# A change to a kernel

A Trainium2 kernel in raw Bass. Each change is traced through the code before it is run; then its result is given, and at the end why.

## The inputs

From the reference program:

~~~python
D_MODEL = 1024
BATCH = 1
SEQ = 512
DEPTH = 2
DEC_BATCH = 8
DEC_SEQ = 1
PAST_LEN = 256
PAGE_SIZE = 128
N_PAGES = PAST_LEN // PAGE_SIZE
HEAD_DIM = 64
W_A = D_MODEL // 2
W_B = D_MODEL - W_A
H_A = W_A // HEAD_DIM
H_B = W_B // HEAD_DIM
H_IDX = 4
D_IDX = 64
TOPK_MAX = 256
D_FF = 4 * D_MODEL
ROPE_THETA = 10000.0
EPS = 1e-6
Q_BLOCK = 128
RET_CHUNK = 128
COL_SIZES = (W_A, W_A, W_A, H_IDX * D_IDX, D_IDX, H_IDX, W_B, W_B, W_B, W_B)
N_IN = sum(COL_SIZES)
kernel_name = "hymba_dsa_retention_decoder_step"
F32 = jnp.float32
_drawn_inputs = setup_inputs
def setup_inputs(seed: int = 0) -> dict:
    key = jax.random.key(seed)
    ks = jax.random.split(key, 20)
    used = DEC_BATCH * N_PAGES
    n_pool = used + max(1, used // 4)
    nrm = jax.random.normal
    def gain(k, shape):
        return 1.0 + 0.05 * nrm(k, shape, F32)
    page_table = jax.random.permutation(ks[0], n_pool)[:used].reshape(DEC_BATCH, N_PAGES).astype(jnp.int32)
    return {
        "x_prompt": nrm(ks[1], (BATCH, SEQ, D_MODEL), F32),
        "x_sample": nrm(ks[2], (DEC_BATCH, DEC_SEQ, D_MODEL), F32),
        "cache_k": nrm(ks[3], (DEPTH, n_pool, PAGE_SIZE, H_A, HEAD_DIM), F32),
        "cache_v": nrm(ks[4], (DEPTH, n_pool, PAGE_SIZE, H_A, HEAD_DIM), F32),
        "cache_kidx": nrm(ks[5], (DEPTH, n_pool, PAGE_SIZE, D_IDX), F32),
        "state_ret": nrm(ks[6], (DEPTH, DEC_BATCH, H_B, HEAD_DIM, HEAD_DIM), F32),
        "page_table": page_table,
        "w_in": nrm(ks[7], (DEPTH, D_MODEL, N_IN), F32) * D_MODEL ** -0.5,
        "w_out": nrm(ks[8], (DEPTH, D_MODEL, D_MODEL), F32) * D_MODEL ** -0.5,
        "g_ret": gain(ks[9], (DEPTH, W_B)),
        "g_mix_pre": gain(ks[10], (DEPTH, D_MODEL)),
        "g_mix_post": gain(ks[11], (DEPTH, D_MODEL)),
        "g_ffn_pre": gain(ks[12], (DEPTH, D_MODEL)),
        "g_ffn_post": gain(ks[13], (DEPTH, D_MODEL)),
        "w_up": nrm(ks[14], (DEPTH, D_MODEL, D_FF), F32) * D_MODEL ** -0.5,
        "w_down": nrm(ks[15], (DEPTH, D_FF, D_MODEL), F32) * D_FF ** -0.5,
    }
def setup_inputs(seed=0):
    import zlib
    import numpy as np
    out = dict(_drawn_inputs(seed))
    spreads = {}
    factors = {}
    for name, (base, spread) in spreads.items():
        noise = np.random.default_rng([zlib.crc32(name.encode()), seed]).standard_normal(out[name].shape)
        drawn = base * np.exp(spread * noise) if base else spread * noise
        out[name] = __import__('jax').numpy.asarray(drawn.astype(out[name].dtype))
    for name, factor in factors.items():
        out[name] = (out[name] * factor).astype(out[name].dtype)
    return out
~~~

## The kernel

This version passes the check below. Parts that the changes do not touch are left out, as marked.

~~~python
import numpy as np
import concourse.bass as bass
from concourse import mybir
from contextlib import ExitStack
F32 = mybir.dt.float32
I32 = mybir.dt.int32
ALU = mybir.AluOpType
ACT = mybir.ActivationFunctionType
AX_X = mybir.AxisListType.X
D = 1024
DEPTH = 2
SEQ = 512
NB = 8
# ... lines 14 to 17 left out
HD = 64
# ... lines 19 to 21 left out
P = 128
KD = D // P
TOK = SEQ + NB
HALVES = (slice(0, SEQ // 2), slice(SEQ // 2, TOK))
WIDE = TOK - SEQ // 2
NT = SEQ // P
TILES = NT + 1
TOPK_P = min(256, SEQ // 4)
TOPK_S = min(256, L // 4)
W = 512
# ... lines 32 to 36 left out
U_PROJ, U_OUT, U_HALF, U_UP = 16, 4, 4, 8
U_FFN = U_PROJ + U_OUT + U_HALF
UNITS = U_FFN + 4 * U_UP
# ... lines 40 to 42 left out
BLOCKED = (4, 5, 6)
# ... lines 44 to 53 left out
def token_cols(t):
    return slice(t * P, t * P + rows(t))
# ... lines 56 to 60 left out
def tile_order(c):
    return [NT] + list(range(NT)) if c == CHUNKS - 1 else list(range(TILES))
def parts_of(c):
    return len(BLOCKS) if c in BLOCKED else TILES
def done_base(c):
    return sum(parts_of(m) for m in range(c))
def read_base(c):
    return sum(1 if m in BLOCKED else TILES for m in range(c))
def bank_of(c, i):
    n = done_base(c) + i
    return (0, 1, 2, 3, 5)[n] if n < TILES else n % 2
ATT_BLOCKS = [(4, 6), (4, 7)] + [(5, i) for i in range(len(BLOCKS))] + [(6, i) for i in range(len(BLOCKS))]
GATE_ORDER = [NT, 2, 3, 0, 1]
def block_cost(c, i):
    if c in BLOCKED:
# ... lines 76 to 103 left out
EARLY = 8
# ... lines 105 to 143 left out
def adds_up(q):
    return STAGES[q][0:2] == ("down", 1)
def down_ready(q, which):
    p = STAGES[q][2]
    if p < 2:
        return 4 * p + ("11", "22", "21", "12").index(which) + 1
    return 9 + ("11", "21", "22", "12").index(which) // 2 * 4 + {"11": 2 * p - 4, "21": 2 * p - 3, "22": p - 2, "12": p}[which]
PER_LAYER = dict(
# ... lines 152 to 158 stand in the diff
    ssc_read=1, sbias_ready=1, smx_ready=2, sp_ready=2, om_ready=2, att_read=32, p_ready=32, gate_ready=5,
    kbd_ready=4, attm_ready=8, sbd_ready=4, qtd_ready=3, o_read=5, gvar_ready=5, b_ready=5, sret_ready=1, sopart=1,
    rstd_ready=6, x_ready=32, hn_ready=16, ht_ready=16, u2_ready=24, u3_ready=24, c22_ready=24, c21_ready=24,
    c12_ready=24, ft_ready=64, c11_dve=4, dn_ready=16, knew_done=8, gain_ready=5, osq_ready=5,
    pads_ready=2, sq_used=54, s_ready=96, kidx_in=256, gains_in=32, state_in=16, out_ki=32, out_k=32, out_v=32,
    out_r=48, bounce=64, bounce_o=16, w_slot0=208, w_slot1=208, w_slot2=224, w_slot3=224, c_slot0=128, c_slot1=128,
    c_slot2=128, c_slot3=128)
def item_bank(n):
# ... lines 167 to 183 left out
def build(nc, x, w_idx, w_all, gains, g_first, g_ret, cache_k, cache_v, cache_ki, state, pages, tab_cos, tab_sin,
# ... lines 185 to 187 left out
    with ctx:
# ... lines 189 to 194 left out
        BIG = 4 * TILES * W + 3 * 4 * SEQ
        FFT, SUM_AT, SUM_SET = (KD + FT) * TOK, BIG + 2368, 1024
        arena = sb("arena", [P, BIG + CSLOTS * 4 * L + 3 * W + 256 + 384 + 512])
# ... lines 198 to 209 left out
        kT = part(4 * SEQ, n=SEQ)
        zr = [part(TILES * W, n=W) for _ in range(2)]
        v_tok = part(TILES * W, n=W)
        gate = part(TILES * W, n=W)
        qT = part(4 * SEQ, n=SEQ)
# ... lines 215 to 221 left out
        wi = sb("wi", [P, TILES, NI])
# ... lines 223 to 251 left out
        gn_mu = sb("gn_mu", [P, TILES, NH]); gn_var = sb("gn_var", [P, TILES, NH])
# ... lines 253 to 259 left out
        std_tok = sb("std_tok", [P, TILES])
        rtok = sb("rtok", [P, 3, TILES])
# ... lines 262 to 277 left out
        qr = sb("qr", [P, 32]); kr = sb("kr", [P, 32]); vr = sb("vr", [P, HD])
        op = sb("op", [P, HD]); op2 = caches[0:NB, 2048:3072].rearrange("p (h j e) -> p h j e", h=NH, j=2); o_s = s_sb[1][0:NB]
        gcol = sb("gcol", [P, 4, KD]); gfirst = sb("gfirst", [P, KD]); gret = sb("gret", [P, W])
        cosT = sb("cosT", [P, TILES, HD]); sinT = sb("sinT", [P, TILES, HD])
# ... lines 282 to 317 left out
        proj_done = sem("proj_done")
        proj_read = sem("proj_read")
# ... lines 320 to 326 left out
        proj_c21 = sem("proj_c21")
        proj_scaled = sem("proj_scaled")
        in_sums = sem("in_sums")
        chunk_sums = sem("chunk_sums")
        rope_done = sem("rope_done")
        tr_mm = sem("tr_mm")
        tr_read = sem("tr_read")
        ts_mm = sem("ts_mm")
        ts_read = sem("ts_read")
        dot_mm = sem("dot_mm")
        dot_read = sem("dot_read")
        comb_done = sem("comb_done")
        sdot_mm = sem("sdot_mm")
        srelu_done = sem("srelu_done")
# ... lines 341 to 362 left out
        p_ready = sem("p_ready")
# ... lines 364 to 367 left out
        sig_ready = sem("sig_ready")
# ... lines 369 to 378 left out
        kbd_ready = sem("kbd_ready")
        bounce = sem("bounce")
# ... lines 381 to 430 left out
        def block_read(c, i):
            if c in BLOCKED and BLOCKS[i]:
                taken = {1: proj_p1, 2: proj_c11, 6: proj_u2, 5: proj_p5, 7: proj_u3, 3: proj_c12, 4: proj_c21}[BLOCKS[i]]
                return taken, BLOCKED.index(c) + 1
            return proj_read, read_base(c) + (1 if c in BLOCKED else i + 1)
        def bank_taken(c, i):
            n = done_base(c) + i
            if n < TILES:
                return None
            if n < TILES + 2:
                return proj_read, 2
# ... lines 442 to 446 left out
        def tokens_of(c):
            return {4: zr[1], 5: zr[0], 6: gate}[c]
# ... lines 449 to 455 left out
        def past(s):
            return now[0] * per_layer.get(s.num, 0)
# ... lines 458 to 487 left out
        def _(sp):
            for n in range(len(X_CUTS) - 1):
                k = slice(X_CUTS[n], X_CUTS[n + 1])
                sp.dma_start(x_feat[:, k, :], x[:, k, :]).then_inc(x_in[n], 16)
                if n < len(W_CUTS) - 1:
                    u, cols = W_CUTS[n] // 4, slice(W_CUTS[n] % 4 * W_IDX, (W_CUTS[n] % 4 + W_CUTS[n + 1] - W_CUTS[n]) * W_IDX)
                    sp.dma_start(wring[u][:, cols], w_idx[0, u, :, cols]).then_inc(first_w[n], 16)
            sp.dma_start(pg[:], pages).then_inc(pages_in, 16)
            sp.wait_ge(pages_in, 16)
            page = [sp.value_load(pg[0:1, i:i + 1], min_val=0, max_val=cache_k.shape[1] - 1) for i in range(NB * NPAGES)]
            for l in range(DEPTH):
# ... lines 499 to 501 left out
                def unit(u):
                    if u >= SLOTS:
                        sm, v = unit_used(u - SLOTS)
                        sp.wait_ge(sm, past(sm) + v)
                    elif l:
                        sp.wait_ge(st_mm, past(st_mm) - PER_LAYER["st_mm"] + unit_used(UNITS - SLOTS + u)[1])
                    if U_PROJ + U_OUT <= u < U_FFN:
                        first = U_PROJ + U_OUT + 2 * (u - U_PROJ - U_OUT) - 2
                        src = w_all[l:l + 1, first:first + 2, :, 0:UNIT // 2].rearrange("a b p n -> p (a b) n")
                        dst = wring[u % SLOTS][:].rearrange("p (i n) -> p i n", i=2)
                    else:
                        at = u - 2 if u < U_FFN else u - 2 - U_HALF
                        src, dst = w_all[l:l + 1, at:at + 1].rearrange("a b p n -> (a b p) n"), wring[u % SLOTS][:]
                    sp.dma_start(dst, src).then_inc(w_slot[u % SLOTS], 16)
                def cache_tile(i):
                    if i >= CSLOTS:
                        sp.wait_ge(cache_used, past(cache_used) + i - CSLOTS + 1)
                    c, b = cring[i % CSLOTS], i % NB
                    for j in range(NPAGES):
# ... lines 521 to 527 left out
                        sp.dma_start(dst, src).then_inc(c_slot[i % CSLOTS], 16)
                if l:
                    for u in range(2):
                        sp.wait_ge(st_mm, past(st_mm) - PER_LAYER["st_mm"] + unit_used(UNITS - SLOTS + u)[1])
                        sp.dma_start(wring[u][:, 0:4 * W_IDX], w_idx[l, u]).then_inc(next_w[u], 16)
                for u in range(2, 4):
                    unit(u)
                for b in range(NB):
                    for j in range(NPAGES):
                        src = cache_ki[l:l + 1, bass.ds(page[b * NPAGES + j], 1)].rearrange("a b d k -> (a b d) k")
                        sp.dma_start(kit[:, b, j * PAGE:(j + 1) * PAGE], src).then_inc(kidx_in, 16)
                if l:
                    sp.wait_ge(h_ready, past(h_ready))
                sp.dma_start(gcol[:], layer(gains, "a p k n -> (a p) k n")).then_inc(gains_in, 16)
                sp.dma_start(gret[:], g_ret[l:l + 1].to_broadcast([P, W])).then_inc(gains_in, 16)
                for u in range(4, 8):
                    unit(u)
                for i in range(CSLOTS):
                    cache_tile(i)
                for u in range(8, 10):
                    unit(u)
                for i in range(CSLOTS, NB + CSLOTS):
                    cache_tile(i)
                for u in range(10, 12):
                    unit(u)
                for i in range(NB + CSLOTS, 2 * NB):
# ... lines 554 to 560 stand in the diff
                sp.dma_start(y[:, k:k + 4, HALVES[0]], x_feat[:, k:k + 4, HALVES[0]]).then_inc(y_out, 16)
            for k0, k1 in ((0, 4), (4, 6), (6, KD)):
                sp.wait_ge(y_read, k1)
                sp.dma_start(y[:, k0:k1, HALVES[1]], x_feat[:, k0:k1, HALVES[1]]).then_inc(y_out, 16)
            sp.wait_ge(y_out, 80)
        @block.tensor
        def _(pe):
            mm = nc.tensor.matmul
# ... lines 569 to 590 left out
            def token_sums(h):
                for t in ((0, 1), (2, 3))[h]:
                    last = mm(ps[:, 6 + h, t:t + 1], ssum[:, token_cols(t)], ones[:, 0:1], start=True, stop=True)
                for q4 in range(0, P if h else 0, 32):
                    last = mm(ps[q4:q4 + NB, 6 + h, NT:TILES], ssum[:, SEQ:TOK], ones[:, 0:1], start=True, stop=True)
# ... lines 596 to 639 left out
                            between(i, k)
                    last.then_inc(proj_done, 1)
                    between(i, KD - 1)
            def project_blocks(c, between):
                q = BLOCKED.index(c)
                for i, n in enumerate(BLOCKS):
                    if i < 2:
                        unit_here(2 * c + i)
# ... lines 648 to 664 stand in the diff
                        if n == 0:
                            last = sample_tile(c, i, k)
                        else:
                            a = {1: chunk_block(c, "11"), 2: chunk_block(c, "12"), 3: chunk_block(c, "12"),
                                 4: chunk_block(c, "22"), 5: cs1, 6: cs2, 7: chunk_block(c, "21")}[n][:, j, :]
                            b = {1: h_feat[:, j, low], 2: h_feat[:, 4 + j, low], 3: h_feat[:, 4 + j, high], 4: in4[:, j, low],
                                 5: (last_in1 if c == 6 else in1)[:, j, low], 6: in2[:, j, low], 7: in3[:, j, low]}[n]
                            last = mm(product_bank(c, n)[:, t, :], b, a, start=(opens(n) and k == 0), stop=(j == 3),
# ... lines 673 to 677 left out
            def transpose_group(z, c0, c1):
                g = counts.get(tr_mm.num, 0) - past(tr_mm)
                if g >= 2:
                    pe.wait_ge(tr_read, past(tr_read) + g - 1)
# ... lines 682 to 701 left out
            def beside_q(i, k):
                if (i, k) == (0, KD - 1):
# ... lines 704 to 706 left out
                    pe.wait_ge(rope_done, past(rope_done) + TILES)
                    for c0, c1 in [(0, P), (P, 2 * P), (2 * P, 2 * P + HD)]:
                        transpose_group(zr[0], c0, c1)
                    transpose_sample(zr[0], heads)
                if 1 <= i <= 3 and k % 4 == 1:
                    j = 4 * (i - 1) + k // 2
                    b, h = 1 + j // NI, j % NI
                    if j == 0:
                        pe.wait_ge(tr_read, past(tr_read) + 3)
                    else:
                        pe.wait_ge(dot_read, past(dot_read) + j)
                    for e in range(2):
                        rr = slice(e * HD, (e + 1) * HD)
                        mm(ps[:, 4 + e, 0:(b + 1) * P], qiT[rr, h // 2, b * P:(b + 1) * P], kdup[rr, 0:b + 1, :],
                           start=True, stop=True).then_inc(dot_mm, 1)
                if (i, k) == (3, KD - 1):
                    pe.wait_ge(kidx_in, past(kidx_in) + 16 * NB * NPAGES)
                    pe.wait_ge(ts_read, past(ts_read) + 1)
# ... lines 725 to 728 left out
            def beside_k(i, k):
# ... lines 730 to 734 left out
                if (i, k) == (0, KD - 1):
                    pe.wait_ge(wm_ready, past(wm_ready) + 1)
                    pe.wait_ge(srelu_done, past(srelu_done) + 1)
# ... lines 738 to 740 left out
                if (i, k) == (1, KD - 1):
                    pe.wait_ge(rope_done, past(rope_done) + 2 * TILES)
                    pe.wait_ge(dot_read, past(dot_read) + 3 * NI)
                    transpose_group(zr[1], *pairs[0])
                    transpose_group(zr[1], *pairs[1])
                    transpose_sample(zr[1], pairs)
                if (i, k) in ((2, 1), (2, 3)):
                    transpose_group(zr[1], *pairs[2 + k // 2])
            def beside_v(i, k):
                if (i, k) == (1, KD - 1):
                    pe.wait_ge(rope_done, past(rope_done) + 3 * TILES)
                    pe.wait_ge(ts_read, past(ts_read) + 2)
                    transpose_group(zr[0], *pairs[0])
                    transpose_group(zr[0], *pairs[1])
                    transpose_sample(zr[0], pairs)
                if (i, k) in ((2, 1), (2, 3)):
                    transpose_group(zr[0], *pairs[2 + k // 2])
# ... lines 758 to 774 left out
            def attend(i):
                if i >= 5 and i % 2:
# ... lines 777 to 783 left out
                    for m in range(b + 1):
                        for e in range(2):
                            last = mm(ps[e * HD:(e + 1) * HD, 6 + b % 2, (h // 2) * P:(h // 2 + 1) * P],
                                      v_tok[:, m, (h + e) * HD:(h + e + 1) * HD], pt_sb[e][:, m * P:(m + 1) * P],
# ... lines 788 to 790 left out
                if i < NT * NH and i % 2 == 0:
                    b, h = divmod(i, NH)
                    if i == 0:
                        pe.wait_ge(tr_read, past(tr_read) + 11)
                    else:
                        pe.wait_ge(att_read, past(att_read) + i)
                    for e in range(2):
                        rr = slice(e * HD, (e + 1) * HD)
                        mm(ps[:, 4 + e, 0:(b + 1) * P], qT[rr, h // 2, b * P:(b + 1) * P], kT[rr, h // 2, 0:(b + 1) * P],
# ... lines 800 to 814 left out
            def beside_qb(i, k):
                if (i, k) == (0, 3):
                    sample_scores(1)
                if (i, k) == (1, 5):
                    pe.wait_ge(ssc_read, past(ssc_read) + 1)
                    pe.wait_ge(ts_read, past(ts_read) + 3)
                    pe.wait_ge(proj_read, past(proj_read) + read_base(4))
                    for g in range(2):
                        last = mm(ps[:, 6 + g, 0:W], exps[:, g, :], v_tok[0:NB, NT, :], start=True, stop=True)
# ... lines 824 to 855 left out
            def chunk_scores(c):
                if c:
                    pe.wait_ge(attm_ready, past(attm_ready) + 2 * c)
                for h in range(4):
                    for e in range(2):
                        rr = slice(e * HD, (e + 1) * HD)
                        last = mm(ps[:, 4 + e, h * P:(h + 1) * P], kT[rr, h, c * P:(c + 1) * P],
                                  qT[rr, h, c * P:(c + 1) * P], start=True, stop=True)
                        if h == 3:
                            last.then_inc(ra_mm, 1)
            def chunk_state(c):
                pe.wait_ge(proj_read, past(proj_read) + read_base(7) + c + 2)
# ... lines 868 to 872 left out
                for h in range(4):
                    last = mm(ps[:, 2, h * P:(h + 1) * P], kbd[:, c, h * P:(h + 1) * P],
                              v_tok[:, c, h * P:(h + 1) * P], start=True, stop=True)
                last.then_inc(su_mm, 1)
            def chunk_output(c):
# ... lines 878 to 884 left out
                for h in range(4):
                    if c:
                        mm(ps[:, 6 + c % 2, h * P:(h + 1) * P], qTd[:, h, :], s_bd[:, h, :], start=True, stop=False)
                    for e in (2 * h, 2 * h + 1):
                        last = mm(ps[:, 6 + c % 2, e * HD:(e + 1) * HD], attm[:, e, :], v_tok[:, c, e * HD:(e + 1) * HD],
                                  start=(c == 0), stop=(c == 0 or e % 2 == 1))
                last.then_inc(o_mm, 1)
            def chunk_turn(t):
# ... lines 893 to 896 left out
                for h in range(4):
                    last = nc.tensor.transpose(ps[:, 3, h * r:(h + 1) * r], zr[1][0:r, t, h * P:(h + 1) * P], idn[0:r, 0:r])
                last.then_inc(bt_mm, 1)
            def beside_vb(i, k):
                if i == 0 and k % 2:
                    if k == 1:
                        pe.wait_ge(rope_done, past(rope_done) + 5 * TILES)
                        pe.wait_ge(att_read, past(att_read) + NT * NH)
                    transpose_group(zr[1], *pairs[k // 2])
                if i == 1 and k < 4:
                    transpose_group(zr[0], *pairs[k])
                if (i, k) == (1, 5):
                    pe.wait_ge(tr_read, past(tr_read) + 19)
# ... lines 910 to 929 left out
            hi_low = slice(hi.start, hi.start + SEQ // 2)
# ... lines 931 to 955 left out
            def product(q, n):
# ... lines 957 to 975 left out
                ahead = early_block if q < EARLY else block_at
                a = {1: ahead(q, "11"), 2: ahead(q, "12"), 3: block_at(q, "12"), 4: block_at(q, "22"),
# ... lines 978 to 984 left out
            for l in range(DEPTH):
# ... lines 986 to 996 left out
                for n in range(2 * KD):
                    if n == 0:
                        pe.wait_ge(as_read, past(as_read) + 1)
                        pe.wait_ge(bt_read, past(bt_read) + 2)
                        pe.wait_ge(proj_read, past(proj_read) + read_base(CHUNKS))
                    if n == KD:
                        pe.wait_ge(bt_read, past(bt_read) + TILES)
# ... lines 1004 to 1039 left out
        def _(act):
# ... lines 1041 to 1082 left out
            def token_roots(h):
# ... lines 1084 to 1086 left out
                else:
                    nc.scalar.activation(std_tok[:, 2:NT], ps[:, 7, 2:NT], ACT.Sqrt, bias=eps[:]).then_inc(tok_std, 1)
                    for q4 in range(0, P, 32):
                        rr = slice(q4, q4 + NB)
                        nc.scalar.activation(std_tok[rr, NT:TILES], ps[rr, 7, NT:TILES], ACT.Sqrt, bias=eps[rr]).then_inc(tok_std, 1)
# ... lines 1092 to 1102 left out
            def evacuate(c, i):
                t = NT if c in BLOCKED else tile_order(c)[i]
# ... lines 1105 to 1108 left out
                if c in (3, 7):
                    dst, sc = v_tok[0:r, t, :], 0
                elif c in BLOCKED:
                    dst, sc = tokens_of(c)[0:r, t, :], (1 if c == 5 else 0)
                else:
                    m = c * TILES + t
                    if m >= 3:
                        act.wait_ge(rope_done, past(rope_done) + m - 2)
                    dst, sc = raw[m % 3][0:r, 0:(W if c else W_IDX - NI)], 0
                pieces = sample_cols(c) if t == NT else [(0, W if c else W_IDX)]
                for g, (c0, c1) in enumerate(pieces):
                    rr, end = slice(32 * g, 32 * g + r), (W if c else W_IDX - NI)
# ... lines 1121 to 1125 left out
                    done = proj_read if g == len(pieces) - 1 else act_step
# ... lines 1127 to 1129 left out
            def gate_sigmoid(n):
                t = GATE_ORDER[n]
                r = rows(t)
                e = gate_tmp[t][0:r]
                act.wait_ge(proj_done, past(proj_done) + product_at(6, 7))
                nc.scalar.activation(e, gate[0:r, t, :], ACT.Sigmoid).then_inc(sig_ready, 1)
                act.wait_ge(sig_ready, up(sig_ready))
# ... lines 1137 to 1157 left out
            def scale_quad(c, which, summed):
                act.wait_ge(summed, past(summed) + BLOCKED.index(c) + 1)
                scaled(c, which, quad_of(c, which), proj_scaled)
            def ahead(c, i):
                if c > 4 and i == 1:
                    take_p1(c)
                if c > 4 and i == 2:
                    evacuate(c, 1)
                if c > 4 and i == 3:
                    take_first(c)
                if c > 4 and i == 5:
                    take_p5(c)
            def beside(c, i, s):
# ... lines 1171 to 1174 left out
                if (c, i, s) == (5, 1, 0):
# ... lines 1176 to 1178 left out
                    scale_quad(4, "21", proj_c21)
# ... lines 1180 to 1183 left out
                if (c, i, s) == (6, 0, 1):
                    scale_quad(5, "21", proj_c21)
# ... lines 1186 to 1189 left out
                if (c, i, s) == (6, 7, 2):
                    gate_sigmoid(0)
            def take_groups(dsts):
                for d in dsts:
                    act.wait_ge(tr_mm, counts.get(tr_read.num, 0) + 1)
                    src = ps[:, 4 + (counts.get(tr_read.num, 0) - past(tr_read)) % 2, :]
                    if d is kdup:
                        keys = src[0:HD].rearrange("p (b n) -> p b n", n=P)
                        nc.scalar.activation(kdup[0:HD], keys, ACT.Copy).then_inc(act_step, 1)
                        act.wait_ge(act_step, up(act_step))
                        nc.scalar.activation(kdup[HD:P], keys, ACT.Copy).then_inc(tr_read, 1)
                        act.wait_ge(tr_read, up(tr_read))
                    else:
                        nc.scalar.activation(d, src, ACT.Copy).then_inc(tr_read, 1)
                        act.wait_ge(tr_read, up(tr_read))
# ... lines 1205 to 1276 left out
            for l in range(DEPTH):
# ... lines 1278 to 1283 left out
                for i in range(2, TILES):
                    evacuate(0, i)
                evacuate(1, 0)
                take_groups([qiT[:, 0, :], qiT[:, 1, :], kdup])
# ... lines 1288 to 1290 left out
                nc.scalar.activation(kit[:, :, PAST], ps[0:HD, 7, NI * NB:(NI + 1) * NB], ACT.Copy).then_inc(ts_read, 1)
                act.wait_ge(ts_read, up(ts_read))
                act.dma_start(ki_out[bass.ds(l, 1)].rearrange("a (t p) n -> p (a t) n", p=P), zr[0][:, 0:NT, NI * HD:(NI + 1) * HD]).then_inc(out_ki, 16)
                act.dma_start(kis_out[bass.ds(l, 1)].rearrange("a p n -> (a p) n"), zr[0][0:NB, NT, NI * HD:(NI + 1) * HD]).then_inc(out_ki, 16)
                for j in range(3 * NI):
# ... lines 1296 to 1299 left out
                    nc.scalar.activation(s_sb[j % 2][:, 0:(b + 1) * P], ps[:, 4 + j % 2, 0:(b + 1) * P], ACT.Relu).then_inc(dot_read, 1)
                    act.wait_ge(dot_read, up(dot_read))
# ... lines 1302 to 1304 left out
                nc.scalar.activation(rs[:], ps[:, 2:4, 0:L], ACT.Relu).then_inc(srelu_done, 1)
                act.wait_ge(srelu_done, up(srelu_done))
# ... lines 1307 to 1312 left out
                take_groups([qT[:, h, :] for h in range(4)])
# ... lines 1314 to 1317 left out
                nc.scalar.activation(qs[HD:P, :, 1:104:34], q_s[HD:P], ACT.Copy).then_inc(ts_read, 1)
                act.wait_ge(ts_read, up(ts_read))
                for i in range(2, TILES):
# ... lines 1321 to 1323 left out
                take_groups([kT[:, h, :] for h in range(4)])
                act.wait_ge(ts_mm, past(ts_mm) + 3)
                nc.scalar.activation(kTs[:], ps[:, 7, 0:4 * NB].rearrange("p (h b) -> p h b", b=NB), ACT.Copy).then_inc(ts_read, 1)
                act.wait_ge(ts_read, up(ts_read))
                act.dma_start(k_out[bass.ds(l, 1)].rearrange("a (t p) n -> p (a t) n", p=P), zr[0][:, 0:NT, :]).then_inc(out_k, 16)
                act.dma_start(ks_out[bass.ds(l, 1)].rearrange("a p n -> (a p) n"), zr[0][0:NB, NT, :]).then_inc(out_k, 16)
# ... lines 1330 to 1337 left out
                act.dma_start(v_out[bass.ds(l, 1)].rearrange("a (t p) n -> p (a t) n", p=P), v_tok[:, 0:NT, :]).then_inc(out_v, 16)
                act.dma_start(vs_out[bass.ds(l, 1)].rearrange("a p n -> (a p) n"), v_tok[0:NB, NT, :]).then_inc(out_v, 16)
# ... lines 1340 to 1348 left out
                take_first(4)
                take_p5(4)
                for c, i in ATT_BLOCKS:
                    steps = head_steps(c, i)
                    ahead(c, i)
                    for s, (slot, step) in enumerate(steps):
                        attend(step)
# ... lines 1356 to 1376 stand in the diff
                evacuate(7, 3)
                turned(0)
                gn_root(1)
                evacuate(7, 4)
                turned(1)
                act.wait_ge(sopart, past(sopart) + 1)
                act.dma_start(op2[:].rearrange("b h j e -> b (h j) e"), op[:]).then_inc(bounce_o, 16)
# ... lines 1384 to 1387 left out
                act.wait_ge(bounce, past(bounce) + 64)
# ... lines 1389 to 1514 left out
        def _(dve):
# ... lines 1516 to 1536 left out
            def rope(c, i):
                nh = NH if c else NI + 1
                t, r = i, rows(i)
                if c in BLOCKED:
                    if t < NT:
                        dve.wait_ge(proj_scaled, past(proj_scaled) + 3 * BLOCKED.index(c) + (3 if t < 2 else 2))
                    else:
                        dve.wait_ge(proj_read, past(proj_read) + read_base(c) + 1)
                    z = tokens_of(c)
                    src = z[0:r, t, :]
                else:
                    dve.wait_ge(proj_read, past(proj_read) + read_base(c) + t + 1)
                    z = zr[c % 2]
                    src = raw[(c * TILES + t) % 3][0:r, 0:nh * HD]
                a = src.rearrange("p (h d) -> p h d", d=HD)
                zt = z[0:r, t, 0:nh * HD]
                t2 = rope_tmp[0:r, 0:nh * HD].rearrange("p (h d) -> p h d", d=HD)
                cs = cosT[0:r, t:t + 1, :].to_broadcast([r, nh, HD])
                sn = sinT[0:r, t:t + 1, :].to_broadcast([r, nh, HD])
                v.tensor_tensor(t2[:, :, 0:32], a[:, :, 32:64], sn[:, :, 0:32], ALU.mult).then_inc(dve_step, 1)
                dve.wait_ge(dve_step, up(dve_step))
                v.tensor_tensor(t2[:, :, 32:64], a[:, :, 0:32], sn[:, :, 32:64], ALU.mult).then_inc(dve_step, 1)
                dve.wait_ge(dve_step, up(dve_step))
                v.tensor_tensor(zt.rearrange("p (h d) -> p h d", d=HD), a, cs, ALU.mult).then_inc(dve_step, 1)
                dve.wait_ge(dve_step, up(dve_step))
                v.tensor_tensor(zt, zt, rope_tmp[0:r, 0:nh * HD], ALU.add).then_inc(rope_done, 1)
                dve.wait_ge(rope_done, up(rope_done))
            def chunk_u2(c):
                dve.wait_ge(proj_p1, past(proj_p1) + BLOCKED.index(c) + 1)
                dve.wait_ge(proj_done, past(proj_done) + product_at(c, 6))
                v.tensor_tensor(quad_of(c, "12"), product_bank(c, 6), quad_of(c, "21"), ALU.add).then_inc(proj_u2, 1)
                dve.wait_ge(proj_u2, up(proj_u2))
            def chunk_u3(c):
                dve.wait_ge(proj_done, past(proj_done) + product_at(c, 7))
                v.tensor_tensor(quad_of(c, "21"), product_bank(c, 7), quad_of(c, "21"), ALU.add).then_inc(proj_u3, 1)
                dve.wait_ge(proj_u3, up(proj_u3))
            def chunk_c22(c):
                dve.wait_ge(proj_p5, past(proj_p5) + BLOCKED.index(c) + 1)
                v.tensor_tensor(quad_of(c, "22"), quad_of(c, "22"), quad_of(c, "21"), ALU.add).then_inc(proj_c22, 1)
                dve.wait_ge(proj_c22, up(proj_c22))
            def chunk_c12(c):
                dve.wait_ge(proj_done, past(proj_done) + product_at(c, 3))
                v.tensor_tensor(quad_of(c, "12"), product_bank(c, 3), quad_of(c, "12"), ALU.add).then_inc(proj_c12, 1)
                dve.wait_ge(proj_c12, up(proj_c12))
            def chunk_c21(c):
                dve.wait_ge(proj_done, past(proj_done) + product_at(c, 4))
                v.tensor_tensor(quad_of(c, "21"), quad_of(c, "21"), product_bank(c, 4), ALU.subtract).then_inc(proj_c21, 1)
                dve.wait_ge(proj_c21, up(proj_c21))
            def combine(j):
                b, h = 1 + j // NI, j % NI
                dve.wait_ge(dot_read, past(dot_read) + j + 1)
# ... lines 1588 to 1628 left out
                    dve.wait_ge(p_ready, up(p_ready))
            def gate_mult(n):
                t = GATE_ORDER[n]
                r = rows(t)
                dve.wait_ge(sig_ready, past(sig_ready) + n + 1)
                dve.wait_ge(gain_ready, past(gain_ready) + n + 1)
                v.tensor_tensor(gate[0:r, t, :], gate[0:r, t, :], gate_tmp[t][0:r], ALU.mult).then_inc(gate_ready, 1)
                dve.wait_ge(gate_ready, up(gate_ready))
# ... lines 1637 to 1642 stand in the diff
            stv = st[:].rearrange("p (d e) -> p d e", e=HD)
            def sample_state(q):
                d8 = slice(8 * q, 8 * q + 8)
                tv = rt[0][:].rearrange("p (d e) -> p d e", e=HD)
                if q == 0:
                    dve.wait_ge(bounce, past(bounce) + 64)
                    dve.wait_ge(state_in, past(state_in) + 16)
                v.tensor_tensor(tv, kr[:, d8].rearrange("p (d o) -> p d o", o=1).to_broadcast([P, 8, HD]),
                                vr[:].rearrange("p (o e) -> p o e", o=1).to_broadcast([P, 8, HD]), ALU.mult).then_inc(dve_step, 1)
# ... lines 1652 to 1656 left out
                v.tensor_tensor(tv, stv[:, d8, :], qr[:, d8].rearrange("p (d o) -> p d o", o=1).to_broadcast([P, 8, HD]), ALU.mult).then_inc(dve_step, 1)
# ... lines 1658 to 1673 left out
            def next_state(c):
# ... lines 1675 to 1677 left out
                for e in range(2):
                    rr, cc = slice(HD * e, HD * e + HD), slice(HD * e, HD * e + HD)
# ... lines 1680 to 1689 left out
                if c < NT - 1:
                    v.tensor_tensor(qTd[:], qT[:, :, (c + 1) * P:(c + 2) * P], qdec[:], ALU.mult).then_inc(qtd_ready, 1)
                    dve.wait_ge(qtd_ready, up(qtd_ready))
            oc = zr[1]
# ... lines 1694 to 1729 left out
            hi_low = slice(hi.start, hi.start + SEQ // 2)
# ... lines 1731 to 1810 left out
            def token_scales(h):
                dve.wait_ge(tok_std, past(tok_std) + (6 if h else 1))
                ts = slice(2, TILES) if h else slice(0, 2)
# ... lines 1814 to 1817 left out
                v.tensor_scalar(rtok[:, 2, ts], rtok[:, 0, ts], NI ** -0.5 * HD ** -0.5, None, ALU.mult).then_inc(rtok_ready, 1)
                dve.wait_ge(rtok_ready, up(rtok_ready))
            def own_values(g):
                dve.wait_ge(cache_used, past(cache_used) + NB + 4 * g + 4)
                dve.wait_ge(vrep_ready, past(vrep_ready) + g + 1)
                v.scalar_tensor_tensor(vrep[:, g, :], vrep[:, g, :], ps_s[:, g, PAST:L], ps[:, 2 + g, :],
                                       ALU.mult, ALU.add).then_inc(dve_step, 1)
                dve.wait_ge(dve_step, up(dve_step))
# ... lines 1826 to 1879 stand in the diff
                now[0] = l
                if l == 0:
                    token_scales(0)
                    token_scales(1)
                    dve.wait_ge(tabs_in, 32)
                rope(0, 0)
                rope(0, 1)
                if l:
                    token_scales(1)
                for i in range(2, TILES):
                    rope(0, i)
                if l == 0:
                    dve.wait_ge(const_in, 16 * CONSTS)
                wv = wi[0:NB, NT:TILES, :]
# ... lines 1894 to 1897 left out
                rope(1, 0)
                for j in range(3 * NI):
                    combine(j)
                    if j % 4 == 3:
                        rope(1, 1 + j // 4)
                rope(1, 4)
# ... lines 1904 to 1907 left out
                rope(2, 0)
                select_top(sc[1], top8[:], TOPK_P // 8 - 6)
                block_mask(1)
                rope(2, 1)
# ... lines 1912 to 1917 left out
                rope(2, 2)
                select_top(sc[2], top8[:], 3)
                rope(2, 3)
                select_top(sc[2], top8[:], 3)
                rope(2, 4)
# ... lines 1923 to 1935 left out
                    dve.wait_ge(dve_step, up(dve_step))
                    v.tensor_scalar(ps_s[:, g, :], ps_s[:, g, :], ris[:, g:g + 1], None, ALU.mult).then_inc(sp_ready, 1)
                    dve.wait_ge(sp_ready, up(sp_ready))
                select_top(sc[3], top8[:], 4)
                chunk_u2(4)
                select_top(sc[3], top8[:], TOPK_P // 8 - 15)
                block_mask(3)
# ... lines 1943 to 1961 stand in the diff
                    centre(c)
                    if c < NT - 1:
                        decay_scores(c + 1)
                    variance(c)
                    if c < 2:
                        sample_state(c + 2)
                    if c == 3:
# ... lines 1969 to 2051 left out
        def _(pool):
            pool.wait_ge(zeroed, 1)
            counts, up = counter()
            def centred_squares(t):
# ... lines 2056 to 2059 left out
                nc.gpsimd.tensor_tensor(osq[0:r], zr[1][0:r, t, :], zr[1][0:r, t, :], ALU.mult).then_inc(osq_ready, 1)
# ... lines 2061 to 2085 left out
            def input_sum(n):
                low, high = slice(0, 2 * P), slice(2 * P, SEQ)
                if n == 1:
                    if now[0]:
                        pool.wait_ge(h_ready, past(h_ready))
                    else:
                        pool.wait_ge(first_h, KD)
                if n == 4:
                    pool.wait_ge(rope_done, past(rope_done) + 3 * TILES)
                b11, b12 = h_feat[:, 0:4, low], h_feat[:, 0:4, high]
                b21, b22 = h_feat[:, 4:8, low], h_feat[:, 4:8, high]
                if n == 5:
# ... lines 2098 to 2104 stand in the diff
                q = BLOCKED.index(c)
                if n == 1:
                    for u in (2 * c, 2 * c + 1):
                        pool.wait_ge(w_slot[u % SLOTS], past(w_slot[u % SLOTS]) + 16 * (u // SLOTS + (u % SLOTS >= 2)))
                    if q:
                        pool.wait_ge(proj_done, past(proj_done) + product_at(BLOCKED[q - 1], 5))
                    else:
                        pool.wait_ge(dot_mm, past(dot_mm) + 3 * NI)
                if n == 3:
                    pool.wait_ge(proj_done, past(proj_done) + product_at(c, 0))
                if n == 4:
                    pool.wait_ge(proj_done, past(proj_done) + product_at(c, 2))
# ... lines 2117 to 2123 stand in the diff
                sum_pair(q, 1)
                sum_pair(q, 2)
                sum_pair(q, 3)
            def last_sum(q):
                sum_pair(q, 4)
            for l in range(DEPTH):
                now[0] = l
                pool.wait_ge(ts_read, past(ts_read) + 3)
# ... lines 2132 to 2151 left out
                for n, t in enumerate(GATE_ORDER):
                    r = rows(t)
                    pool.wait_ge(sig_ready, past(sig_ready) + n + 1)
# ... lines 2155 to 2188 left out
def constants():
# ... lines 2190 to 2192 left out
    pos = np.zeros((P, TILES), f)
# ... lines 2194 to 2275 left out
~~~

## The check

Each version is built for the chip and then run in the instruction-level simulator with its race detector on. The run must end, and the outputs must be finite and agree with the reference within bounds. A version can fail by a data race, a semaphore race, a deadlock, NaN or inf, wrong values, a read of memory that it has not written, or a refusal by the build. The simulator fills memory that was never written with NaN and refuses most reads of bytes that still belong to an earlier tile. The race detector takes semaphore waits and drains, with what follows from them, as order. Queue order serves between TensorE's matmuls and transposes, except in the row-tile case below; on another engine it does not order a compute instruction's write after an earlier compute instruction's read, whatever the distance. It also counts as data races, when nothing orders them, two engines on one PSUM bank and 32-partition quadrant, reads included; two matmuls from different row tiles of one tiling mode into one bank and quadrant; and two Pool instructions in which different Q7 cores both read or both write the same 16 partitions, the cores being counted from each operand's start partition. A wait on an engine's compute instruction covers its earlier compute instructions. Most reads of SBUF or PSUM bytes last written under another tensor's name are refused, padding included.

## Change 1, to the kernel above

~~~diff
--- before.py
+++ after.py
@@ -152,7 +152,7 @@
     proj_done=49, tok_mm=2, tr_mm=19, ts_mm=3, dot_mm=12, sdot_mm=1, wm_mm=1, ssc_mm=1, cache_used=16,
     vrep_mm=1, spt_mm=1, att_mm=32, pt_mm=32, pv_mm=32, as_mm=1, ra_mm=8, su_mm=4, o_mm=4, bt_mm=5, mt_done=16,
     stat_mm=6, st_mm=168, tok_std=6, proj_read=28, proj_p1=3, proj_c11=3, proj_p5=3, proj_u2=3, proj_u3=3, proj_c22=3, proj_c12=3,
-    proj_c21=3, proj_scaled=9, in_sums=10, chunk_sums=24, sig_ready=5, tr_read=19, ts_read=3, dot_read=12, srelu_done=1,
+    proj_c21=3, proj_scaled=9, in_sums=20, chunk_sums=48, sig_ready=5, tr_read=19, ts_read=3, dot_read=12, srelu_done=1,
     wm_ready=1, sp_exp=2, vrep_ready=2, spt_ready=1, p_exp=32, pt_ready=32, as_read=1, blk_read=4,
     gstd_ready=5, bt_read=5, sq_ready=64, wo_read=16, std_ready=6, h_ready=32, p1_ready=24, c11_act=20, f11_ready=16,
     f22_ready=16, f21_ready=16, f12_ready=16, rtok_ready=2, rope_done=25, wx_ready=1, comb_done=12, bias_ready=3,
@@ -554,7 +554,18 @@
                     cache_tile(i)
                 sp.wait_ge(cache_used, past(cache_used) + 2 * NB)
                 sp.dma_start(st, layer(state, "a p n -> (a p) n")).then_inc(state_in, 16)
-                for u in range(12, UNITS):
+                for u in range(12, 18):
+                    unit(u)
+                zq = zr[1][0:NB, NT, :].rearrange("b (r d) -> b r d", d=32)
+                zk = zr[0][0:NB, NT, :].rearrange("b (r d) -> b r d", d=32)
+                vv = v_tok[0:NB, NT, :].rearrange("b (r d) -> b r d", d=HD)
+                sp.wait_ge(rope_done, past(rope_done) + 5 * TILES)
+                sp.wait_ge(proj_read, past(proj_read) + read_base(7) + 1)
+                sp.dma_start(qr[:], zq).then_inc(bounce, 16)
+                sp.dma_start(kr[:], zk).then_inc(bounce, 16)
+                for j in range(2):
+                    sp.dma_start(vr[j:P:2, :], vv).then_inc(bounce, 16)
+                for u in range(18, UNITS):
                     unit(u)
             for k in range(0, KD, 4):
                 sp.wait_ge(x_ready, past(x_ready) + 2 * KD + k + 4)
@@ -648,17 +659,17 @@
                     taken, value = bank_taken(c, i)
                     pe.wait_ge(taken, past(taken) + value)
                     if n == 6:
-                        pe.wait_ge(chunk_sums, past(chunk_sums) + 2 * (4 * q + 2))
-                        pe.wait_ge(in_sums, past(in_sums) + 2 * 2)
+                        pe.wait_ge(chunk_sums, past(chunk_sums) + 4 * (4 * q + 2))
+                        pe.wait_ge(in_sums, past(in_sums) + 4 * 2)
                     if n == 5 and c == 6:
-                        pe.wait_ge(in_sums, past(in_sums) + 2 * 5)
+                        pe.wait_ge(in_sums, past(in_sums) + 4 * 5)
                     if n == 7:
-                        pe.wait_ge(chunk_sums, past(chunk_sums) + 2 * (4 * q + 3))
-                        pe.wait_ge(in_sums, past(in_sums) + 2 * 3)
+                        pe.wait_ge(chunk_sums, past(chunk_sums) + 4 * (4 * q + 3))
+                        pe.wait_ge(in_sums, past(in_sums) + 4 * 3)
                     if n == 3:
-                        pe.wait_ge(chunk_sums, past(chunk_sums) + 2 * (4 * q + 4))
+                        pe.wait_ge(chunk_sums, past(chunk_sums) + 4 * (4 * q + 4))
                     if n == 4:
-                        pe.wait_ge(in_sums, past(in_sums) + 2 * 4)
+                        pe.wait_ge(in_sums, past(in_sums) + 4 * 4)
                     for k in range(KD):
                         t, j = divmod(k, 4)
                         low, high = slice(t * P, (t + 1) * P), slice((t + 2) * P, (t + 3) * P)
@@ -1356,21 +1367,13 @@
                         beside(c, i, s)
                 block_out(NT - 1)
                 scale_quad(6, "21", proj_c21)
-                take_groups([qT[:, h, :] for h in range(4)])
-                gate_sigmoid(1)
-                take_groups([kT[:, h, :] for h in range(4)])
+                take_groups([qT[:, 0, :], qT[:, 1, :]])
+                for n in range(1, TILES):
+                    gate_sigmoid(n)
+                    take_groups([(qT[:, 2, :], qT[:, 3, :], kT[:, 0, :], kT[:, 1, :])[n - 1]])
+                take_groups([kT[:, 2, :], kT[:, 3, :]])
                 act.wait_ge(out_v, past(out_v) + 32)
                 evacuate(7, 0)
-                gate_sigmoid(2)
-                gate_sigmoid(3)
-                gate_sigmoid(4)
-                zq = zr[1][0:NB, NT, :].rearrange("b (r d) -> b r d", d=32)
-                zk = zr[0][0:NB, NT, :].rearrange("b (r d) -> b r d", d=32)
-                vv = v_tok[0:NB, NT, :].rearrange("b (r d) -> b r d", d=HD)
-                act.dma_start(qr[:], zq).then_inc(bounce, 16)
-                act.dma_start(kr[:], zk).then_inc(bounce, 16)
-                for j in range(2):
-                    act.dma_start(vr[j:P:2, :], vv).then_inc(bounce, 16)
                 evacuate(7, 1)
                 evacuate(7, 2)
                 gn_root(0)
@@ -1637,6 +1640,7 @@
             def decayed_keys(t):
                 if t == 0:
                     dve.wait_ge(proj_done, past(proj_done) + product_at(6, 5))
+                    dve.wait_ge(chunk_sums, past(chunk_sums) + 4 * 4 * len(BLOCKED))
                 v.tensor_tensor(kbd[:, t, :].rearrange("p (h d) -> p h d", d=HD), zr[0][:, t, :].rearrange("p (h d) -> p h d", d=HD),
                                 kdec[:].rearrange("p (h o) -> p h o", o=1).to_broadcast([P, NH, HD]), ALU.mult).then_inc(kbd_ready, 1)
                 dve.wait_ge(kbd_ready, up(kbd_ready))
@@ -1826,54 +1830,29 @@
                 vg = vrep[:, g, :].rearrange("p (h d) -> p h d", d=HD)
                 v.tensor_tensor(vg, vg, dg[:].rearrange("p (h o) -> p h o", o=1).to_broadcast([P, NH, HD]), ALU.mult).then_inc(om_ready, 1)
                 dve.wait_ge(om_ready, up(om_ready))
+            def ahead(c, i):
+                if i == 7:
+                    chunk_c12(c)
+                if i == 0:
+                    chunk_c21(c - 1)
+                if i == 4:
+                    chunk_u2(c)
+                if c > 4 and i == 6:
+                    chunk_u3(c)
+                    chunk_c22(c)
+            turns = {(5, 0, 1): (4, 2), (5, 2, 0): (4, 3), (5, 3, 0): (4, 0), (5, 4, 0): (4, 1), (5, 5, 0): (5, NT),
+                     (6, 0, 1): (5, 2), (6, 2, 0): (5, 3), (6, 3, 0): (5, 0), (6, 4, 0): (5, 1)}
             def beside(c, i, s):
-                if (c, i, s) == (4, 7, 0):
+                if (c, i, s) == (4, 6, 1):
                     own_values(1)
-                    chunk_c12(4)
-                if (c, i, s) == (5, 0, 0):
-                    chunk_c21(4)
-                if (c, i, s) == (5, 0, 1):
-                    rope(4, 2)
-                if (c, i, s) == (5, 2, 0):
-                    rope(4, 3)
-                if (c, i, s) == (5, 2, 1):
-                    rope(4, 0)
-                if (c, i, s) == (5, 3, 0):
-                    rope(4, 1)
-                if (c, i, s) == (5, 4, 0):
-                    chunk_u2(5)
-                if (c, i, s) == (5, 5, 0):
-                    rope(4, NT)
-                if (c, i, s) == (5, 6, 0):
-                    chunk_u3(5)
-                    chunk_c22(5)
-                if (c, i, s) == (5, 7, 0):
-                    chunk_c12(5)
-                if (c, i, s) == (6, 0, 0):
-                    chunk_c21(5)
-                    rope(5, NT)
-                if (c, i, s) == (6, 0, 1):
-                    rope(5, 2)
-                if (c, i, s) == (6, 1, 0):
-                    rope(5, 3)
-                if (c, i, s) == (6, 2, 0):
-                    rope(5, 0)
-                if (c, i, s) == (6, 2, 1):
-                    rope(5, 1)
-                if (c, i, s) == (6, 4, 0):
-                    chunk_u2(6)
+                if (c, i, s) in turns:
+                    rope(*turns[c, i, s])
                 if (c, i, s) == (6, 5, 0):
                     decayed_keys(0)
-                if (c, i, s) == (6, 5, 1):
                     decayed_keys(1)
                 if (c, i, s) == (6, 6, 0):
-                    chunk_u3(6)
-                    chunk_c22(6)
+                    decayed_keys(2)
                 if (c, i, s) == (6, 6, 1):
-                    decayed_keys(2)
-                if (c, i, s) == (6, 7, 0):
-                    chunk_c12(6)
-                if (c, i, s) == (6, 7, 1):
                     decayed_keys(3)
             sc = masks
             for l in range(DEPTH):
@@ -1943,19 +1922,18 @@
                 own_values(0)
                 chunk_u3(4)
                 chunk_c22(4)
+                rope(4, NT)
                 for c, i in ATT_BLOCKS:
                     steps = head_steps(c, i)
+                    ahead(c, i)
                     for s, (slot, step) in enumerate(steps):
                         attend(step)
                         beside(c, i, s)
                 chunk_c21(6)
-                gate_mult(0)
+                for n in range(TILES):
+                    gate_mult(n)
                 decay_scores(0)
-                gate_mult(1)
-                gate_mult(2)
                 sample_state(0)
-                gate_mult(3)
-                gate_mult(4)
                 sample_state(1)
                 for c in range(NT):
                     next_state(c)
@@ -2098,7 +2076,7 @@
                     pool.wait_ge(cache_used, past(cache_used) + 2 * NB)
                 dst, in0, in1_ = {1: (in1, b12, b11), 2: (in2, b22, in1), 3: (in3, b22, b12), 4: (in4, in2, b21),
                                   5: (last_in1, b12, b11)}[n]
-                for e in (slice(0, 2), slice(2, 4)):
+                for e in range(4):
                     nc.gpsimd.tensor_tensor(dst[:, e], in0[:, e], in1_[:, e], ALU.subtract).then_inc(in_sums, 1)
                     pool.wait_ge(in_sums, up(in_sums))
             def chunk_sum(c, n):
@@ -2117,7 +2095,7 @@
                 a11, a12, a21, a22 = (chunk_block(c, which) for which in ("11", "12", "21", "22"))
                 dst, in0, in1_, op = {1: (cs1, a21, a22, ALU.add), 2: (cs2, cs1, a11, ALU.subtract),
                                       3: (a21, a11, a21, ALU.subtract), 4: (a12, a12, cs2, ALU.subtract)}[n]
-                for e in (slice(0, 2), slice(2, 4)):
+                for e in range(4):
                     nc.gpsimd.tensor_tensor(dst[:, e], in0[:, e], in1_[:, e], op).then_inc(chunk_sums, 1)
                     pool.wait_ge(chunk_sums, up(chunk_sums))
             def weight_sums(q):
~~~

### Trace

1. The diff in order, without judgement.
 - PER_LAYER: `in_sums` 10→20, `chunk_sums` 24→48.
 - SP: `unit(u)` splits at 18. Four bounce DMAs into `qr`, `kr`, `vr` sit between, behind waits on `rope_done` and `proj_read`.
 - PE: `in_sums` and `chunk_sums` thresholds change from 2* to 4*.
 - ACT: `take_groups` and `gate_sigmoid` interleave, and the bounce DMAs leave.
 - DVE: `decayed_keys` gains a `chunk_sums` wait. `ahead` and a `turns` table replace the long `beside`. `rope(4, NT)` precedes the loop, and the gate multiplies are grouped.
 - Pool: `for e in range(4)` in both sum helpers.

2. Sum counts. `input_sum` runs for n = 1..5, and 5 × 4 = 20. Three chunks × 4 sums × 4 pieces = 48. Both match PER_LAYER, so layer 1's `past` offsets are right. `dst[:, e]` with an integer gives a [P, 256] operand over each of blocks 0..3, the same area as the two pairs. These are SBUF operands on Pool, which is legal, and each piece is followed by `pool.wait_ge(..., up(...))`.

3. PE thresholds. For c = 4 (q = 0), product 6 waits for chunk_sums 8 = sums 1 and 2 complete, and product 7 for 12. Product 3 waits for 16. For c = 6 (q = 2) the values are 40, 44 and 48. The inputs wait for 8, 12 and 16, and `last_in1` for 20. Were a printed consumer left at 2*, it would read half-made sums; none is. Whether an omitted line waits on either semaphore cannot be seen.

4. Block order. ACT's `ahead` takes p1 at i=1, the sample tile at 2, product 2 at 3 and p5 at 5. DVE takes u2 at 4, u3 at 6, c12 at 7 and c21 at the next 0. This fits products 1,0,2,6,5,7,3,4 at i = 0..7.

5. Could DVE's `ahead(c, i)`, now in front of that block's attends, deadlock? At (5,4) `chunk_u2(5)` waits for product 6, made at i=3. PE needs at most attends of blocks up to 3 for it, and DVE has issued those. At (5,6) product 7 is from i=5; at (5,7) product 3 is from i=6; at (6,0) `chunk_c21(5)` needs chunk 5's last product. Each wait points at a finished block. Coverage: c12 for 4, 5, 6 at i=7; c21 for 4, 5 at i=0, and 6 after the loop; u2, u3 and c22 for 5 and 6, with chunk 4's u3 and c22 printed before the loop and its u2 earlier. Nothing is lost or doubled.

6. Ropes. Before the loop: (4,NT). Then (4,2),(4,3),(4,0),(4,1),(5,NT),(5,2),(5,3),(5,0),(5,1). Ten in all, so `rope_done` reaches 25 a layer. (4,0) at (5,3,0) needs proj_scaled 3; ACT scales "21" of chunk 4 at (5,1,0), after `chunk_c21(4)` at DVE (5,0). (5,2) needs 5 and keeps its slot; (5,0) needs 6, from ACT (6,0,1). (5,NT) at (5,5,0) needs proj_read 22, from ACT's `evacuate(5, 1)` at i=2. (4,NT) needs 21; DVE has just passed p5 of chunk 4. The exact line of `evacuate(4, 1)` is left out, though block order puts it ahead of `take_p5(4)`.

7. Do all keys exist? `head_steps` is left out. (4,6,1) and (6,3,0) are new. (5,3,0) was used before, and 32 heads over 18 blocks leave nearly two steps each. No printed line shows either key missing. A missing one would lose `own_values(1)` or a rope.

8. `own_values(1)` at (4,6,1), one step earlier, waits for cache_used 16 and vrep_ready 2. `own_values(0)` already needed 12 and 1. If PE finishes the cache tiles only after an attend that needs a later DVE step, a cycle forms. PE's issue point is left out, so this stays a risk and not a finding.

9. `decayed_keys(0)` at (6,5,0) waits for chunk_sums 48, which covers Pool's last read of `cs2`. Pool's sum 4 of chunk 6 waits for product 2, at i=2, and PE needs the same sum for product 3 at i=6. DVE's wait at i=5 therefore hangs on nothing later that is printed. The keys read `zr[0][:, t]` after `rope(5, 1)` at (6,4,0), in tiles 0, 1, 2, 3, four increments as `kbd_ready=4` says.

10. ACT takes. The order is qT0, qT1, then qT2, qT3, kT0, kT1 after sigmoids 1..4, then kT2, kT3. That is the old order, and bank 4/5 parity follows the count. `gate_sigmoid` waits for product 7 only; could `gate_tmp` overlie an operand of products 3 or 4? The first two takes wait for chunk 7's `tr_mm`, issued behind those products. The Trainium skill's TensorE page says matmuls complete in program order, so all of chunk 6 is done. Tiles 0 and 1 of `gate` are scaled before the takes, and `tr_read` waits on ACT cover that write. The full placement of `gate_tmp` is left out.

11. Bounce DMAs. Removed from ACT: queue placement after the takes and `evacuate(7, 0)`. SP now waits for rope_done 25, making both sample tiles final, and proj_read 20+3+1 = 24. Chunk 7's order starts with NT, so `v_tok[0:NB, NT]` is complete. Increments: 16 × 4 = 64, and both waiters wait for the full 64, as the Trainium skill's DMA page requires of a completion count.

12. Can SP hang there? Units 14..17 are issued first. Chunk 7 needs 14 and 15; units 16 and 17 reuse slots of 12 and 13, chunk 6's. Unit 18 belongs to the output product, later than `sample_state(0)`. ACT reaches `evacuate(7, 0)` without bounce. No cycle.

13. Overwrites. Layer 1's bounce rewrites `qr`, `kr`, `vr`, read by layer 0's `sample_state`. SP has passed layer-0 `st_mm` and `h_ready` waits, which follow from that output. `centre` writes zr[1] only after DVE's `sample_state(0)` wait on bounce, which ends the DMA's read.

14. Grouped `gate_mult`: sig_ready 1..5 come from ACT sigmoids that wait for product 7, the takes between them need `tr_mm`, and PE issues the transposes before the chunk scores. Pool's gain needs sig_ready; its remaining lines are left out. No printed line makes it wait for `decay_scores(0)`.

15. Weighing. No printed line gives a certain fault. The open places are the steps behind (4,6,1) and (6,3,0), and a possible cycle over cache_used. The riskiest new access is SP's read of zr and v_tok, closed by `sp.wait_ge(rope_done, past(rope_done) + 5 * TILES)` and the `proj_read` wait after it. The forecast is that the version passes.

Verdict before the run: it passes the check (chance of passing: 77 in 100).

### Result

The version passed the check. It also gave the right result on a Trainium2 chip.

## Why change 1 passed

A near version failed with a data race:

~~~text
RaceCondition: Single-core race (core 0)
WRITE(arena) without proper synchronization with prior op READ(arena) which is Pool instruction #78, but this WRITE is only synchronized with Pool instructions through #77.
Prior Instruction I-13632 :  PL TensorTensor wait:S[proj_done]>=39 out=[dt.float32@wring1_set:[[2048, 128], [1, 256]]] in=[dt.float32@wring1_set:[[2048, 128], [1, 256]], dt.float32@arena_set+15360:[[23184, 128], [1, 256]]] op=AluOpType.subtract  update:S[chunk_sums]++1
[cut]
~~~

From that version to this one:

~~~diff
--- before.py
+++ after.py
@@ -1641,4 +1641,5 @@
                 if t == 0:
                     dve.wait_ge(proj_done, past(proj_done) + product_at(6, 5))
+                    dve.wait_ge(chunk_sums, past(chunk_sums) + 4 * 4 * len(BLOCKED))
                 v.tensor_tensor(kbd[:, t, :].rearrange("p (h d) -> p h d", d=HD), zr[0][:, t, :].rearrange("p (h d) -> p h d", d=HD),
                                 kdec[:].rearrange("p (h o) -> p h o", o=1).to_broadcast([P, NH, HD]), ALU.mult).then_inc(kbd_ready, 1)
~~~

The place most easily broken is `kbd`, written by DVE while Pool may still read a chunk-sum operand in `arena`. The added `dve.wait_ge(chunk_sums, past(chunk_sums) + 4 * 4 * len(BLOCKED))` waits for 48, every piece of the three chunks, before the first `decayed_keys`.

The near version lacks only that line. Its message names Pool I-13632, a subtract with `wait:S[proj_done]>=39`. 39 is 20 + 8 + 8 + 3, product 2 of chunk 6, so this is sum 4, `(a12, a12, cs2, ALU.subtract)`, in its first piece. Product 5 (41) orders nothing about it. `chunk_u3(6)` waits for product 7, and PE starts that after chunk_sums 44, the end of sum 3. This fits "only synchronized with Pool instructions through #77" where the read is #78.

The writer is not named. It is likely `decayed_keys(2)`, moved from (6,6,1) to (6,6,0). In the kernel before the change the attend at (6,6,1) likely followed PE's sum-4 wait for product 3, and `chunk_c12(6)` stood before `decayed_keys(3)`. The rule, from the message: a write needs a wait covering another engine's earlier read. The wait closes no cycle, since sum 4 needs only product 2.

The trace in hindsight. The forecast was right. Step 9 decided it: the wait for 48 "covers Pool's last read of `cs2`", and sum 4 hangs only on product 2, which precedes the wait. The near run confirms that this read was the live hazard. The step did not mention that key 2 moved one step earlier and that key 3 moved ahead of `chunk_c12(6)`. The recounts agree: 20 and 48 sums, thresholds 40, 44 and 48, ropes 25, proj_read 21, 22 and 24. The pass settles, for the checker, the doubts of steps 7 and 8 over the loop keys and a cycle over `cache_used`. It also settles those over `gate_tmp` in step 10, the bounce DMAs in steps 11 to 13 and the gain lines in step 14. Steps 6, 7, 8, 10 and 14 rested partly on left-out lines.

To carry over. When writes into reused memory move earlier in an engine's order, list every other engine's last read of those bytes, and check that a wait reaches each one. A wait on a matmul covers only the Pool work that this matmul or an earlier TensorE instruction waited for, directly or through another engine's waits.
